# A change to a kernel

A Trainium2 kernel in raw Bass. Each change is traced through the code before it is run; then its result is given, and at the end why.

## The inputs

From the reference program:

~~~python
D_MODEL = 1024
BATCH = 1
SEQ = 512
DEPTH = 2
HEAD_DIM = 64
N_EVEN = (DEPTH + 1) // 2
N_ODD = DEPTH // 2
NORM_EPS = 1e-6
D_FF = ((8 * D_MODEL // 3 + 255) // 256) * 256
POOL_WINDOWS = (2, 4, 8, 16)
POOL_GROUPS = len(POOL_WINDOWS)
POOL_WIDTH = D_MODEL // 4
POOL_GC = POOL_WIDTH // POOL_GROUPS
ATTN_Q_HEADS = (3 * D_MODEL // 4) // HEAD_DIM
ATTN_KV_HEADS = ATTN_Q_HEADS // 3
GQA_GROUP = ATTN_Q_HEADS // ATTN_KV_HEADS
WINDOW = 128
ATTN_BLOCK = 128
ROPE_THETA = 10000.0
EVEN_IN = POOL_WIDTH + (ATTN_Q_HEADS + 2 * ATTN_KV_HEADS) * HEAD_DIM
EVEN_MIX = POOL_WIDTH + ATTN_Q_HEADS * HEAD_DIM
CONV_CH = D_MODEL // 2
CONV_K = 31
SSM_INNER = D_MODEL
SSM_HEAD_DIM = 64
SSM_HEADS = SSM_INNER // SSM_HEAD_DIM
SSM_GROUPS = 4
SSM_STATE = 128
SSM_CONV = 4
SSM_CHUNK = 128
SSM_XBC = SSM_INNER + 2 * SSM_GROUPS * SSM_STATE
ODD_IN = 2 * CONV_CH + SSM_INNER + SSM_XBC + 2 * SSM_HEADS
ODD_MIX = CONV_CH + SSM_INNER
GRID_W = 64
Q_BLOCK = 128
EPS = 1e-6
def setup_inputs(seed=0):
    out = dict(first_inputs(seed))
    for name, value in second_inputs(seed + 1).items():
        if name != "x":
            out[name + "_2"] = value
    return out
def setup_inputs(seed=0):
    import zlib
    import numpy as np
    out = dict(_drawn_inputs(seed))
    spreads = {}
    factors = {'ev_sink': 8.0,
     'cv_ln_b': 4.383,
     'ssm_conv_b': 2.782,
     'q_norm_g_2': 7.412,
     'k_norm_g_2': 7.501,
     'q_a_norm_g_2': 5.779}
    for name, (base, spread) in spreads.items():
        noise = np.random.default_rng([zlib.crc32(name.encode()), seed]).standard_normal(out[name].shape)
        drawn = base * np.exp(spread * noise) if base else spread * noise
        out[name] = jnp.asarray(drawn.astype(out[name].dtype))
    for name, factor in factors.items():
        out[name] = (out[name] * factor).astype(out[name].dtype)
    return out
~~~

## The kernel

This version passes the check below. Parts that the changes do not touch are left out, as marked.

~~~python
from contextlib import ExitStack
import concourse.bass as bass
import numpy as np
from concourse import mybir
P = 128
S = 512
D = 1024
KD = D // P
F = 2816
NF = F // P
EPS = 1e-6
RING = 6
AHEAD = 5
HALF = S // 2
# ... lines 15 to 17 left out
PIECES = 4
# ... lines 19 to 24 left out
STAT, SPREAD = 5, 6
# ... lines 26 to 29 left out
HD = 64
# ... lines 31 to 43 left out
QR, KR = 3, 2
# ... lines 45 to 50 left out
class Counts:
    def __init__(self):
        self.blocks = 0
        self.tiles = 0
# ... lines 55 to 57 left out
        self.norms = 0
        self.xr = 0
        self.xn = 0
# ... lines 61 to 66 left out
    def copy(self):
        k = Counts()
        k.blocks, k.tiles, k.hidden, k.sums, k.squares = self.blocks, self.tiles, self.hidden, self.sums, self.squares
        k.norms, k.xr, k.xn, k.units, k.heads = self.norms, self.xr, self.xn, self.units, self.heads
# ... lines 71 to 75 left out
class Chain:
    def __init__(self, eng, sem):
        self.eng, self.sem, self.n = eng, sem, 0
    def step(self, ins):
        self.n += 1
        ins.then_inc(self.sem, 1)
        return self.n
    def link(self, ins):
        self.eng.wait_ge(self.sem, self.step(ins))
def build(nc, t, stop=99):
    with ExitStack() as ctx:
        def sb(name, shape, dt=F32):
            return ctx.enter_context(nc.sbuf_tensor(name, shape, dt))
        def sem(name):
            return ctx.enter_context(nc.semaphore(name))
# ... lines 91 to 98 left out
        w_raw, = over("w_lo", ("w_raw", [P, RING, 1024], F32))
        w_lo = sb("w_lo", [P, RING, 1024], F32R)
        w_hi = sb("w_hi", [P, RING, 1024], F32R)
        ident = sb("ident", [P, P])
        meancol = sb("meancol", [P, 6])
        gains = sb("gains", [P, 20, KD])
# ... lines 105 to 107 left out
        tmp = sb("tmp", [P, 2, S])
# ... lines 109 to 134 left out
        o_sum, o_product = sqsum[:], tmp[:]
# ... lines 136 to 149 left out
        with ExitStack() as same:
            scores = [same.enter_context(nc.psum_tensor(f"scores{i}", [P, 2, S], F32)) for i in range(2)]
        bank = [ctx.enter_context(nc.psum_tensor(f"bank{i}", [P, S], F32)) for i in range(8)]
        gains_loaded, x_loaded = sem("gains_loaded"), [sem(f"x_loaded{i}") for i in range(PIECES)]
        pool_made, dve_made = sem("pool_made"), sem("dve_made")
        w_loaded = [sem(f"w_loaded{i}") for i in range(RING)]
        w_rounded, w_rest = sem("w_rounded"), sem("w_rest")
        blocks_done, acc_drained = sem("blocks_done"), sem("acc_drained")
        silu_done, hh_done, hl_done = sem("silu_done"), sem("hh_done"), sem("hl_done")
        y_squared, sum_used = sem("y_squared"), sem("sum_used")
        dve_step = sem("dve_step")
        x_ready, x_squared = sem("x_ready"), sem("x_squared")
        squares_added, c_added = sem("squares_added"), sem("c_added")
        squares_summed, std_ready = sem("squares_summed"), sem("std_ready")
        h_ready = sem("h_ready")
        rstd_ready, spread_ready = sem("rstd_ready"), sem("spread_ready")
# ... lines 166 to 171 stand in the diff
        scores_ready, rowmax_ready, probs_ready = sem("scores_ready"), sem("rowmax_ready"), sem("probs_ready")
        sums_inverted, probs_scaled = sem("sums_inverted"), sem("probs_scaled")
        turned_a, turned_b, copied_a, copied_b = sem("turned_a"), sem("turned_b"), sem("copied_a"), sem("copied_b")
        attended, head_rounded, head_split = sem("attended"), sem("head_rounded"), sem("head_split")
        a_ready, glu_done, xbc_done, z_done = sem("a_ready"), sem("glu_done"), sem("xbc_done"), sem("z_done")
        xbc_convolved, conv_tap, conv_added, conv_product = (
            sem(n) for n in ("xbc_convolved", "conv_tap", "conv_added", "conv_product"))
        dt_arg, dt_exp, dt_log, steps_ready = sem("dt_arg"), sem("dt_exp"), sem("dt_log"), sem("steps_ready")
        parts_ready = sem("parts_ready")
        centered, normed, g_silu, g_rounded, g_split = (sem(n) for n in ("centered", "normed", "g_silu", "g_rounded", "g_split"))
        cb_summed, cb_copied = sem("cb_summed"), sem("cb_copied")
        xbc_drained, xbc_begun, g_made = sem("xbc_drained"), sem("xbc_begun"), sem("g_made")
        conv_made, conv_copied = sem("conv_made"), sem("conv_copied")
        decays_spread, exps_ready, weighted = sem("decays_spread"), sem("exps_ready"), sem("weighted")
        scanned, pair_read, gated = sem("scanned"), sem("pair_read"), sem("gated")
        up_done, rstd2_ready, cn_ready = sem("up_done"), sem("rstd2_ready"), sem("cn_ready")
        gate_ready, merged, merged_rounded, merged_split = (sem(n) for n in ("gate_ready", "merged", "merged_rounded", "merged_split"))
# ... lines 189 to 193 left out
        def drained(n):
            return ACCS + n + 1
        widths = []
        rounded = [0]
        def half(h):
            return slice(h * HALF, (h + 1) * HALF)
        def load(sp, g, src):
            if g >= RING:
                sp.wait_ge(blocks_done, block_done(g - RING))
            sp.dma_start(w_raw[:, g % RING, 0:src.shape[1]], src).then_inc(w_loaded[g % RING], 16)
        def round_to(act, n):
            for g in range(rounded[0], min(n, len(widths))):
                act.wait_ge(w_loaded[g % RING], (g // RING + 1) * 16)
                act.activation(w_hi[:, g % RING, 0:widths[g]], w_raw[:, g % RING, 0:widths[g]], ACT.Copy)\
                   .then_inc(w_rounded, 1)
                rounded[0] = g + 1
        def round_ahead(act, g):
            round_to(act, g + AHEAD + 1)
        def rest_block(pool, g):
            slot, width = g % RING, widths[g]
            pool.wait_ge(w_rounded, g + 1)
            for at in range(0, width, PIECE):
                part = slice(at, min(at + PIECE, width))
                ins = pool.tensor_tensor(w_lo[:, slot, part], w_raw[:, slot, part], w_hi[:, slot, part].bitcast(F32), ALU.subtract)
            ins.then_inc(w_rest, 1)
        def three(pe, out, slot, k, hi, lo, first, last):
            wh, wl = w_hi[:, slot, k * P:(k + 1) * P], w_lo[:, slot, k * P:(k + 1) * P]
            pe.matmul(out, wh, hi, start=first, stop=False)
            pe.matmul(out, wh, lo, start=False, stop=False)
            return pe.matmul(out, wl, hi, start=False, stop=last)
        def products(pe, out, slot, hi, lo, first, last):
            for k in range(len(hi)):
                mm = three(pe, out, slot, k, hi[k], lo[k], first and k == 0, last and k == len(hi) - 1)
            mm.then_inc(blocks_done, 1)
        def sum_squares(pe, src, first, mean=0, to=STAT):
            for n in range(4):
                mm = pe.matmul(bank[to][:, n:n + 1], src[:, n * P:(n + 1) * P], meancol[:, mean:mean + 1],
                               start=first and n == 0, stop=True, skip_group_check=True)
            mm.then_inc(squares_summed, 1)
        def spread(pe, c, to=SPREAD):
            pe.wait_ge(rstd_ready, c.norms + 1)
            for n in range(4):
                mm = pe.transpose(bank[to][:, n * P:(n + 1) * P], stat[:, 1, n:n + 1].to_broadcast([P, P]), ident[:])
            mm.then_inc(spread_ready, 1)
# ... lines 238 to 240 left out
        def rstd(dve, c):
            dve.wait_ge(std_ready, c.at("std") + 1)
            dve.reciprocal(stat[:, 1, 0:4], stat[:, 0, 0:4]).then_inc(rstd_ready, 1)
            dve.wait_ge(spread_ready, c.norms + 1)
# ... lines 245 to 254 left out
        def post_spread_pe(pe, e, h):
            pe.wait_ge(rstd_ready, e.norms + 1 + h)
            for n in (2 * h, 2 * h + 1):
                mm = pe.transpose(bank[SPREAD + h][:, (n - 2 * h) * P:(n - 2 * h + 1) * P],
                                  stat[:, 1, n:n + 1].to_broadcast([P, P]), ident[:])
            mm.then_inc(spread_ready, 1)
# ... lines 261 to 264 left out
        def post_rstd_dve(dve, e, h):
            dve.wait_ge(std_ready, e.at("std") + 1 + h)
            dve.reciprocal(stat[:, 1, 2 * h:2 * h + 2], stat[:, 0, 2 * h:2 * h + 2]).then_inc(rstd_ready, 1)
        def post_end(c):
            c.norms += 2
            c.add("std", 2)
            c.squares += 2
        def tail_pe(pe, k, e, parts):
            T, g = k.tiles, k.blocks
            for h in range(2):
                pe.wait_ge(acc_drained, acc_free(T + h))
                n = 0
                for b, (hi, lo) in enumerate(parts):
                    if h == 0:
                        pe.wait_ge(w_rest, g + b + 1)
                    for q in range(len(hi)):
# ... lines 281 to 284 left out
                        mm = three(pe, bank[(T + h) % ACCS][:, 0:HALF], (g + b) % RING, q, hi[q][:, half(h)], lo[q][:, half(h)],
# ... lines 286 to 293 left out
        def tail_square_act(act, c, e, h, y=None):
            if y is not None:
                act.wait_ge(acc_drained, drained(e.tiles - 2 + h))
                src = y[:, KD - 1, half(h)]
            else:
                act.wait_ge(*((half_done, e.at("half")) if h == 0 else (blocks_done, block_done(e.blocks - 1))))
                src = bank[(e.tiles - 2 + h) % ACCS][:, 0:HALF]
            act.activation(sq[:, 1, half(h)], src, ACT.Square).then_inc(y_squared, 1)
        def tail_copy_dve(dve, e, h, y, added):
            src = bank[(e.tiles - 2 + h) % ACCS][:, 0:HALF]
            if added:
                dve.wait_ge(*((half_done, e.at("half")) if h == 0 else (blocks_done, block_done(e.blocks - 1))))
                dve.tensor_tensor(y[:, KD - 1, half(h)], y[:, KD - 1, half(h)], src, ALU.add).then_inc(acc_drained, 1)
            else:
                dve.wait_ge(y_squared, e.at("ysq") - 1 + h)
                dve.tensor_copy(y[:, KD - 1, half(h)], src).then_inc(acc_drained, 1)
        def grow_dve(dve, ch, e, gain, y, added, short, low):
            tail_copy_dve(dve, e, 0, y, added)
            post_rstd_dve(dve, e, 0)
            at = {}
            def scaled(i):
                h, k = divmod(i, KD)
                if i % KD == 0:
                    dve.wait_ge(spread_ready, e.norms + 1 + h)
                if i >= 4:
                    dve.wait_ge(x_ready, e.xr + i - 3)
                at[i] = ch.step(dve.scalar_tensor_tensor(
                    out=tmp[:, i // 2 % 2, half(i % 2)], in0=y[:, k, half(h)], scalar=gains[:, gain, k:k + 1],
                    in1=bank[SPREAD + h][:, 0:HALF], op0=ALU.mult, op1=ALU.mult))
            scaled(0)
            for i in range(2 * KD):
                h, k = divmod(i, KD)
                dve.wait_ge(dve_step, at[i])
                dve.tensor_tensor(x[:, k, half(h)], x[:, k, half(h)], tmp[:, i // 2 % 2, half(i % 2)], ALU.add)\
                   .then_inc(x_ready, 1)
                if i == (3 if added or short else 5):
                    tail_copy_dve(dve, e, 1, y, added)
                if i == (5 if short else 6):
                    post_rstd_dve(dve, e, 1)
                    dve.wait_ge(acc_drained, drained(e.tiles - 1))
                if i + 1 < 2 * KD:
# ... lines 335 to 340 stand in the diff
            c = e.copy()
            if prev is not None:
                post_end(c)
            def low(i):
                h, k = divmod(i, KD)
                dve.wait_ge(xh_ready, c.xn + i + 1)
                dve.scalar_tensor_tensor(out=xl[:, k, half(h)], in0=x[:, k, half(h)], scalar=gains[:, gain, k:k + 1],
                                         in1=xh[:, k, half(h)].bitcast(F32), op0=ALU.mult, op1=ALU.subtract)\
                   .then_inc(xl_ready, 1)
            if prev is None:
                for i in range(2 * KD):
                    low(i)
            else:
                grow_dve(dve, ch, e, *prev, low)
            dve.wait_ge(x_squared, c.at("sq") + 2 * KD)
            for k in range(1, KD):
                ins = dve.tensor_tensor(sqsum[:], work[:, 0, :] if k == 1 else sqsum[:], work[:, k, :], ALU.add)
                if k < KD - 1:
                    ch.link(ins)
                else:
                    ins.then_inc(x_added, 1)
            rstd(dve, c)
            ch.link(dve.tensor_copy(factor, bank[SPREAD][:]))
        def pre_act(act, e, gain, first, y=None, short=False):
            c, L = e.copy(), e.blocks
            if not first:
# ... lines 367 to 371 left out
            for i in range(2 * KD):
                h, k = divmod(i, KD)
                if first:
                    act.wait_ge(x_loaded[i // (2 * KD // PIECES)], 16)
                else:
                    act.wait_ge(x_ready, e.xr + i + 1)
                act.activation(xh[:, k, half(h)], x[:, k, half(h)], ACT.Copy, scale=gains[:, gain, k:k + 1])\
                   .then_inc(xh_ready, 1)
                act.activation(work[:, k, half(h)], x[:, k, half(h)], ACT.Square).then_inc(x_squared, 1)
                if i == (1 if short else 3) and not first:
# ... lines 382 to 388 stand in the diff
                if i == 2 * KD - 3:
                    round_to(act, L + FIRST)
            round_to(act, L + RING)
            std(act, c, 1)
        def pre_pe(pe, e, first, opened):
            B, T = e.blocks, e.tiles
            c = e.copy()
            if not first:
# ... lines 397 to 403 stand in the diff
                    out, slot = bank[(T + j) % ACCS][:, half(h)], (B + j) % RING
                    pe.matmul(out, w_hi[:, slot, k * P:(k + 1) * P], xh[:, k, half(h)], start=k == 0, stop=False)
                    pe.matmul(out, w_lo[:, slot, k * P:(k + 1) * P], xh[:, k, half(h)], start=False, stop=False)
            def low(i, tiles):
                h, k = divmod(i, KD)
                pe.wait_ge(xl_ready, c.xn + i + 1)
                for j in tiles:
                    out, slot = bank[(T + j) % ACCS][:, half(h)], (B + j) % RING
# ... lines 412 to 418 stand in the diff
                    post_spread_pe(pe, e, 1)
                pe.wait_ge(xh_ready, c.xn + i + 1)
                high(i, range(opened))
                for j in lows(i):
                    low(j, range(opened))
            for j in range(opened, FIRST):
                pe.wait_ge(acc_drained, acc_free(T + j))
                pe.wait_ge(w_rest, B + j + 1)
                for k in range(KD):
# ... lines 428 to 436 left out
        def pre_end(c, first):
            if not first:
                post_end(c)
                c.xr += 2 * KD
            c.norms += 1
# ... lines 442 to 445 left out
            c.xn += 2 * KD
        def square(act, c, k, src):
            if k >= 2:
                act.wait_ge(squares_added, c.at("added") + max(1, k - 2))
            act.activation(sq[:, k % 2, :], src[:, k, :], ACT.Square).then_inc(x_squared, 1)
        def add_squares(pool, c, n=KD):
            for k in range(1, n):
                pool.wait_ge(x_squared, c.at("sq") + k + 1)
                if k >= 2:
                    pool.wait_ge(squares_added, c.at("added") + k - 1)
                pool.tensor_tensor(sqsum[:], sq[:, 0, :] if k == 1 else sqsum[:], sq[:, k % 2, :], ALU.add)\
                    .then_inc(squares_added, 1)
        def norm_dve(dve, c, src, gain):
            rstd(dve, c)
            def scaled(k):
                if k >= 2:
                    dve.wait_ge(xl_ready, c.xn + k - 1)
                dve.scalar_tensor_tensor(
                    out=tmp[:, k % 2, :], in0=src[:, k, :], scalar=gain(k),
                    in1=bank[SPREAD][:], op0=ALU.mult, op1=ALU.mult).then_inc(xn_ready, 1)
            scaled(0)
            for k in range(KD):
                if k + 1 < KD:
                    scaled(k + 1)
                dve.wait_ge(xh_ready, c.xn + k + 1)
                dve.tensor_tensor(xl[:, k, :], tmp[:, k % 2, :], xh[:, k, :].bitcast(F32), ALU.subtract)\
                   .then_inc(xl_ready, 1)
            dve.wait_ge(xl_ready, c.xn + KD)
        def norm_end(c):
            c.norms += 1
            c.add("std", 1)
            c.add("sq", KD)
            c.add("added", KD - 1)
            c.squares += 1
            c.xn += KD
            c.add("xnr", KD)
        def y_act(act, c, m, y):
            act.wait_ge(sum_used, c.sums + m + 1)
            act.wait_ge(acc_drained, drained(c.tiles + m))
# ... lines 485 to 487 left out
        def tail_act(act, c, last, nblk):
            round_to(act, last + 1 + min(RING - nblk, FIRST - 1))
# ... lines 490 to 497 left out
        def out_end(c):
# ... lines 499 to 501 left out
            c.add("half", 1)
# ... lines 503 to 510 left out
        def ffn_pe(pe, c, e):
            B, T = c.blocks, c.tiles
            for j in range(FIRST, 2 * NF):
                pe.wait_ge(acc_drained, acc_free(T + j))
                pe.wait_ge(w_rest, B + j + 1)
# ... lines 516 to 527 left out
        def ffn_act(act, c, e):
            B, T, H = c.blocks, c.tiles, c.hidden
            for n in range(NF):
                for j in (2 * n, 2 * n + 1):
                    round_ahead(act, B + j)
                act.wait_ge(acc_drained, drained(T + 2 * n))
# ... lines 534 to 539 left out
        def ffn_dve(dve, ch, c):
            B, T, H = c.blocks, c.tiles, c.hidden
            for n in range(NF):
# ... lines 543 to 550 left out
                dve.wait_ge(acc_drained, drained(T + 2 * n + 1))
                dve.tensor_tensor(h[:, n % 2, :], h[:, n % 2, :], sig[:, n % 2, :], ALU.mult).then_inc(h_ready, 1)
                dve.wait_ge(hh_done, H + n + 1)
                dve.tensor_tensor(hl[:, n, :], h[:, n % 2, :], hh[:, n, :].bitcast(F32), ALU.subtract).then_inc(hl_done, 1)
# ... lines 555 to 563 left out
        def stream_sp(sp, g, arr, n, at=None, then=None):
# ... lines 565 to 568 left out
        def stream_pool(pool, g, n):
            for j in range(n):
                rest_block(pool, g + j)
        def xs_of(hi, lo, n, first=0):
            return [hi[:, first + k, :] for k in range(n)], [lo[:, first + k, :] for k in range(n)]
        def take_block(pe, c):
            g = c.blocks
            pe.wait_ge(w_rest, g + 1)
# ... lines 577 to 584 left out
        def out_pe(pe, c, e, parts, first=0):
            for m in range(first, KD - 1):
# ... lines 587 to 589 left out
        def out_act(act, c, nblk, g0, y, done=0):
            load_sqrt(act)
            for m in range(KD - 1):
                for b in range(nblk):
                    if nblk * m + b >= done:
                        round_to(act, min(g0 + nblk * m + b + AHEAD + 1, g0 + nblk * (KD - 1) + RING))
# ... lines 596 to 648 left out
        def attend_dve(dve, ch, c, units, turned):
            n = len(units)
            for s in range(n + BEHIND + 3):
                if s < n:
# ... lines 653 to 658 left out
                    if u["nsink"] is not None:
                        ch.link(dve.scalar_tensor_tensor(out=r[:, 2:4], in0=r[:, 0:2], scalar=-u["scale"], in1=u["nsink"],
                                                         op0=ALU.mult, op1=ALU.min))
                        dve.tensor_tensor(r[:, 6:8], r[:, 2:4], u["nsink"], ALU.subtract).then_inc(rowmax_ready, 1)
# ... lines 663 to 681 left out
                if 0 <= e < n and e % 4 == 3:
                    u, hd = units[e], c.heads + e // 4
                    dve.wait_ge(head_rounded, hd + 1)
                    dve.tensor_tensor(u["lo"], bank[HEADS[hd % 2]][:], u["hi"].bitcast(F32), ALU.subtract)\
                       .then_inc(head_split, 1)
        def attend_act(act, c, units, turned):
            n = len(units)
            for s in range(n + BEHIND + 2):
# ... lines 690 to 696 left out
                if s < n:
# ... lines 698 to 704 left out
                    for side in range(2):
                        scale = u["scale"] if u["col"] is None else stat[:, 0, u["col"] + side:u["col"] + side + 1]
                        ins = act.activation(pbuf[:, g % 4, side, 0:u["keys"]], scores[g % 2][:, side, 0:u["keys"]], ACT.Exp,
                                             bias=r[:, 2 + side:3 + side], scale=scale,
                                             accum_out=r[:, 4 + side:5 + side])
                    ins.then_inc(probs_ready, 1)
# ... lines 711 to 726 left out
        def even_units():
            units = []
            for j, pair in enumerate(EVEN_PAIRS):
                keys = pair[0] // 3 // 2
                for n in range(NB):
                    lo, hi = max(n - 1, 0), min(n + 1, NB - 1)
                    halves = (slice(0, HD), slice(HD, P))
                    units.append(dict(
                        q=[[e_qk[half, 2 + j, n * P:(n + 1) * P]] for half in halves],
                        k=[[e_qk[half, keys, lo * P:(hi + 1) * P]] for half in halves],
                        keys=(hi - lo + 1) * P, scale=HD ** -0.5, col=None, n=n, nsink=e_nsink[:, j, :],
                        masks=[((m - lo) * P, mask) for m, mask in ((n - 1, 0), (n + 1, 1)) if lo <= m <= hi],
                        v=[[e_v[:, keys, m * P + half.start:m * P + half.stop] for m in range(lo, hi + 1)] for half in halves],
                        hi=m_hi[:, 2 + j, :], lo=m_lo[:, 2 + j, :]))
            return units
        even_turned = [tmp, e_u[:, :, 0:S]]
# ... lines 743 to 760 left out
        def even_pe(pe, c, e):
            k = Counts()
            k.blocks = c.blocks + FIRST
            for n, (kind, i) in list(enumerate(EVEN_ORDER))[FIRST:]:
# ... lines 765 to 768 left out
                elif kind == "turn":
                    pe.wait_ge(acc_drained, acc_free(tile))
                    pe.wait_ge(acc_drained, drained(c.tiles + EVEN_ORDER.index(("val", i))))
# ... lines 772 to 784 left out
            pe.wait_ge(acc_drained, drained(c.tiles + len(EVEN_ORDER) - 1))
# ... lines 786 to 795 left out
            def pooled_part():
                pe.wait_ge(pool_split, 2)
                pe.wait_ge(w_rest, B + OPEN)
# ... lines 799 to 806 left out
        def even_act(act, c):
            g = c.blocks
            for n, (kind, i) in enumerate(EVEN_ORDER):
# ... lines 810 to 816 left out
                if kind == "grp":
                    act.wait_ge(acc_drained, drained(c.tiles + n))
                    act.activation(m_hi[:, i, :], tmp[:, i, :], ACT.Copy).then_inc(pool_rounded, 1)
# ... lines 820 to 823 left out
        def even_dve(dve, ch, c):
# ... lines 825 to 830 left out
            def tables():
                for q in range(2):
                    ch.link(dve.tensor_tensor(e_tab[:, q * S:(q + 1) * S], e_tab[:, q * S:(q + 1) * S], bank[SPREAD][:], ALU.mult))
            side = c.at("side")
            def pools(i):
                dve.wait_ge(acc_drained, drained(c.tiles + 1))
# ... lines 837 to 846 left out
                dve.tensor_tensor(e_pw[:, i, :], e_pw[:, i, :], u[:, 8:8 + S], ALU.subtract).then_inc(pooled, 1)
            for n, (kind, i) in enumerate(EVEN_ORDER):
# ... lines 849 to 861 left out
                elif kind == "rot":
# ... lines 863 to 866 left out
                    dve.tensor_tensor(tmp[:, i % 2, :], src, e_tab[:, S:2 * S], ALU.mult).then_inc(acc_drained, 1)
                    dve.wait_ge(acc_drained, drained(c.tiles + n))
                    dve.tensor_tensor(e_qk[:, i - 2, :], e_qk[:, i - 2, :], tmp[:, i % 2, :], ALU.add)\
                       .then_inc(rotated, 1)
                elif kind == "grp":
# ... lines 872 to 874 left out
                    dve.tensor_scalar(tmp[:, i, :], src, e_small[:, i:i + 1], None, ALU.mult).then_inc(acc_drained, 1)
                    dve.wait_ge(pool_rounded, i + 1)
                    dve.tensor_tensor(m_lo[:, i, :], tmp[:, i, :], m_hi[:, i, :].bitcast(F32), ALU.subtract)\
# ... lines 878 to 888 left out
            dve.wait_ge(acc_drained, drained(c.tiles + len(EVEN_ORDER) - 1))
# ... lines 890 to 898 left out
        TURNS = {s: [(q, half)] for half, first in ((0, 0), (1, 12)) for q, s in enumerate(range(first, first + 4))}
# ... lines 900 to 905 left out
        DWC = 5
# ... lines 907 to 916 left out
        def odd_pool(pool, c):
# ... lines 918 to 933 left out
            pool.wait_ge(acc_drained, drained(c.tiles + len(ORDER_ODD) - 1))
# ... lines 935 to 969 left out
        def odd_pe(pe, c, e):
# ... lines 971 to 990 left out
            pe.wait_ge(acc_drained, drained(T - 1))
# ... lines 992 to 999 left out
            for s in range(n + SCAN + 1):
# ... lines 1001 to 1023 left out
                elif s == VAR_AT:
                    pe.wait_ge(squares_added, c.at("added") + CONV_T - 1)
# ... lines 1026 to 1060 left out
            pe.wait_ge(w_rest, B + 4)
            for k4 in range(CONV_T):
                pe.wait_ge(g_split, k4 + 1)
                if k4 == 2:
                    pe.wait_ge(squares_added, k.at("added") + KD - 1)
# ... lines 1066 to 1069 left out
            for k8 in range(KD):
                pe.wait_ge(xl_ready, c.xn + k8 + 1)
# ... lines 1072 to 1080 left out
        def odd_act(act, c):
# ... lines 1082 to 1089 left out
            for at, (kind, n) in enumerate(ORDER_ODD):
# ... lines 1091 to 1104 left out
                if n < 2 * CONV_T and n % 2 == 1:
                    i = n // 2
                    act.wait_ge(acc_drained, drained(T + n))
# ... lines 1108 to 1113 left out
                elif n > 2 * CONV_T + 16:
                    i = n - 2 * CONV_T - 17
                    act.wait_ge(acc_drained, drained(T + at))
# ... lines 1117 to 1155 left out
            for i in range(CONV_T):
# ... lines 1157 to 1165 left out
                act.activation(g_hi[:, i, :], tmp[:, i % 2, :], ACT.Copy).then_inc(g_rounded, 1)
            std(act, y_k, 1)
            for j in range(KD):
                act.wait_ge(xn_ready, c.at("xnr") + j + 1)
                act.activation(xh[:, j, :], tmp[:, j % 2, :], ACT.Copy).then_inc(xh_ready, 1)
            k.tiles = T + len(ORDER_ODD)
            out_act(act, k, 2, B + LAST, o_y, 1)
        def odd_dve(dve, ch, c):
# ... lines 1174 to 1184 left out
            def tap():
# ... lines 1186 to 1190 left out
                ins = conv(dve, i, j, bank[DWC + i][:])
                if j == TAPS[-1]:
                    ins.then_inc(conv_made, 1)
# ... lines 1194 to 1197 left out
            for at, (kind, n) in enumerate(ORDER_ODD):
                src = bank[(T + at) % ACCS]
                if kind == "ta":
                    dve.wait_ge(side_done, side + 1)
                    dve.tensor_copy(o_at, src[:, 0:P]).then_inc(acc_drained, 1)
                    dve.wait_ge(acc_drained, drained(T + at))
                    dve.scalar_tensor_tensor(out=o_bt, in0=o_at, scalar=-1.0, in1=o_at, op0=ALU.mult, op1=ALU.min).then_inc(dt_arg, 1)
                    continue
                if kind == "tb":
# ... lines 1207 to 1209 left out
                    dve.wait_ge(acc_drained, drained(T + at))
# ... lines 1211 to 1219 left out
                    dve.tensor_tensor(o_r3[64:96, :], Bq, o_part[:], ALU.subtract).then_inc(parts_ready, 1)
                    continue
                if kind == "tc":
                    dve.wait_ge(side_done, side + 3)
                    dve.wait_ge(dt_log, 1)
                    dve.tensor_tensor(o_nr[:].rearrange("p a b -> p (a b)"), o_ln, src[:, 0:P], ALU.subtract).then_inc(acc_drained, 1)
                    continue
                dve.wait_ge(blocks_done, block_done(B + n))
                if n < 2 * CONV_T:
# ... lines 1229 to 1231 left out
                    if n % 2:
                        dve.wait_ge(glu_done, i + 1)
                        ins = dve.tensor_tensor(o_g[:, i, :], o_g[:, i, :], work[:, i % 2, :], ALU.mult)
                        if i < CONV_T - 1:
                            ch.link(ins)
                        else:
                            ins.then_inc(g_made, 1)
# ... lines 1239 to 1241 left out
                if n < 2 * CONV_T + 16:
                    i = n - 2 * CONV_T
                    if i >= 2:
                        dve.wait_ge(xbc_done, i - 1)
                        dve.sem_inc(acc_drained, 1)
# ... lines 1247 to 1254 left out
                    for j, (a, b, d) in ((0, (2, S, -2)), (1, (1, S, -1)), (3, (0, S - 1, 1))):
# ... lines 1256 to 1258 left out
                        ins = dve.scalar_tensor_tensor(out=o[:, a:b], in0=src[:, a + d:b + d], scalar=w(j), in1=o[:, a:b],
# ... lines 1260 to 1262 left out
                        else:
                            ins.then_inc(xbc_convolved, 1)
                elif n == 2 * CONV_T + 16:
                    dve.wait_ge(xbc_done, 16)
                    dve.sem_inc(acc_drained, 2)
                    dve.tensor_tensor(A, src[0:32, :], factor[0:32, :], ALU.mult).then_inc(acc_drained, 1)
                    dve.wait_ge(acc_drained, drained(T + at))
# ... lines 1270 to 1296 left out
            for s in range(n + SCAN + 1):
# ... lines 1298 to 1300 left out
                elif s in (MEAN_AT + 4, MEAN_AT + 5):
                    dve.wait_ge(spread_ready, c.norms + 1)
                    for i in (0, 1) if s == MEAN_AT + 4 else (2, 3):
                        dve.tensor_tensor(o_cv[:, i, :], o_cv[:, i, :], bank[1][:], ALU.subtract).then_inc(centered, 1)
# ... lines 1305 to 1307 left out
                elif s in (VAR_AT + 4, VAR_AT + 5):
                    dve.wait_ge(spread_ready, c.norms + 2)
# ... lines 1310 to 1319 left out
                for q, half in TURNS.get(s, ()):
                    dve.wait_ge(cb_summed, staged + 1)
                    dve.tensor_copy(o_xt[:, q, half * S:(half + 1) * S], bank[staged % 2][:]).then_inc(cb_copied, 1)
# ... lines 1323 to 1337 left out
            for i in range(CONV_T):
                dve.wait_ge(g_rounded, i + 1)
                dve.tensor_tensor(g_lo[:, i, :], tmp[:, i % 2, :], g_hi[:, i, :].bitcast(F32), ALU.subtract)\
# ... lines 1341 to 1343 left out
            k.norms += 2
# ... lines 1345 to 1351 left out
        CQ, KV, GK, GQ = 0, 1, 2, 3
# ... lines 1353 to 1366 left out
        def grouped_units():
            halves = (slice(0, HD), slice(HD, P))
            return [dict(q=[[b_qk[half, j, n * P:(n + 1) * P]] for half in halves], k=[[b_qk[half, 4, :]] for half in halves],
                         keys=S, col=8 * j + 2 * n, n=n, nsink=None, masks=[],
                         v=[[b_va[:, m * P + half.start:m * P + half.stop] for m in range(4)] for half in halves],
# ... lines 1372 to 1383 left out
        mix2_turned = [tmp, b_turned]
# ... lines 1385 to 1399 left out
        def mix2_end(c):
# ... lines 1401 to 1408 left out
            c.xn += QR + KR
# ... lines 1410 to 1426 left out
        def mix2_pe(pe, c, e):
# ... lines 1428 to 1448 left out
            for kind, i in ORDER2:
# ... lines 1450 to 1459 left out
                elif kind == "turn":
                    pe.wait_ge(acc_drained, acc_free(tile))
                    pe.wait_ge(acc_drained, drained(c.tiles + TILES2.index(("va", 0))))
# ... lines 1463 to 1477 left out
                elif kind in ("rot", "rotkr", "rotup"):
# ... lines 1479 to 1482 left out
                    pe.wait_ge(acc_drained, drained(c.tiles + TILES2.index(made)))
                    pe.wait_ge(tables_loaded, 48 + 32 * (c.at("tables") + 1))
                    pe.matmul(out, turn, src, start=True, stop=True).then_inc(side_done, 1)
                elif kind in ("upr", "upn"):
                    u = UPS2.index((kind, i))
                    pe.wait_ge(acc_drained, acc_free(tile))
                    if u == 0:
                        pe.wait_ge(xl_ready, c.xn + QR + KR)
                    if u % 2 == 0:
                        up_slot = take_block(pe, k)
                    for q in range(QR):
                        at = (u % 2 * QR + q) * P
                        wh, wl = w_hi[:, up_slot, at:at + P], w_lo[:, up_slot, at:at + P]
# ... lines 1496 to 1499 left out
                elif kind == "kn":
# ... lines 1501 to 1503 left out
                    for q in range(KR):
                        at = (i * KR + q) * P
                        wh, wl = w_hi[:, kn_slot, at:at + P], w_lo[:, kn_slot, at:at + P]
# ... lines 1507 to 1510 left out
                else:
# ... lines 1512 to 1515 left out
                    for q in range(KR):
                        wh, wl = (w[:, vb_slot, q * S:(q + 1) * S] for w in (w_hi, w_lo))
# ... lines 1518 to 1521 left out
            pe.wait_ge(acc_drained, drained(c.tiles + len(TILES2) - 1))
# ... lines 1523 to 1529 left out
            for m in range(KD):
# ... lines 1531 to 1536 left out
                for q, (hi, lo) in enumerate(((ya_hi, ya_lo), (yb_hi, yb_lo))):
                    pe.wait_ge(acc_drained, acc_free(k.tiles))
                    out = bank[k.tiles % ACCS][:]
                    for j in range(4):
                        at = (4 * q + j) * P
                        wh, wl = w_hi[:, slot, at:at + P], w_lo[:, slot, at:at + P]
# ... lines 1543 to 1550 left out
        def mix2_act(act, c, layer):
# ... lines 1552 to 1554 left out
            for kind, i in ORDER2:
# ... lines 1556 to 1564 left out
                if kind in ("qk", "cq", "kv"):
                    q = NORMS2.index((kind, i))
                    act.wait_ge(acc_drained, drained(T + n))
# ... lines 1568 to 1571 left out
                elif kind == "spread" and i >= RAWS:
                    for q in range(QR if i == RAWS else KR):
                        j = q if i == RAWS else QR + q
                        if q == (QR if i == RAWS else KR) - 1:
                            act.wait_ge(acc_drained, drained(T + n))
                        else:
                            act.wait_ge(cn_ready, (QR + KR - 2) * c.at("tables") + (q if i == RAWS else QR - 1 + q) + 1)
                        act.activation(c_hi[:, j, :], tmp[:, j % 2, :], ACT.Copy).then_inc(xh_ready, 1)
# ... lines 1580 to 1583 left out
            for m in range(KD):
                for q in range(2):
                    round_ahead(act, g)
                    g += 1
                    act.wait_ge(acc_drained, drained(T + 4 * m + q))
# ... lines 1589 to 1596 left out
        def mix2_dve(dve, ch, c):
# ... lines 1598 to 1600 left out
            xn = c.xn
            n, lins = -1, 0
            for kind, i in ORDER2:
                if kind == "add":
                    first, many = (0, QR) if i == CQ else (QR, KR)
                    dve.wait_ge(x_squared, c.at("sq") + first + many)
                    for q in range(first + 1, first + many):
                        ins = dve.tensor_tensor(b_sq(first), b_sq(first), b_sq(q), ALU.add)
                        if q < first + many - 1:
                            ch.link(ins)
                    ins.then_inc(c_added, 1)
# ... lines 1612 to 1646 left out
                elif kind == "spread":
# ... lines 1648 to 1650 left out
                    for q in range(many):
                        j = q if i == RAWS else QR + q
                        if j >= 2:
                            dve.wait_ge(xl_ready, xn + j - 1)
                        dve.scalar_tensor_tensor(out=tmp[:, j % 2, :], in0=c_raw[:, j, :], scalar=b_small[:, 2 + j:3 + j],
                                                 in1=src[:], op0=ALU.mult, op1=ALU.mult)\
                           .then_inc(acc_drained if q == many - 1 else cn_ready, 1)
                        dve.wait_ge(xh_ready, xn + j + 1)
                        dve.tensor_tensor(c_lo[:, j, :], tmp[:, j % 2, :], c_hi[:, j, :].bitcast(F32), ALU.subtract)\
                           .then_inc(xl_ready, 1)
                    dve.wait_ge(xl_ready, xn + j + 1)
# ... lines 1662 to 1698 left out
            for m in range(KD):
# ... lines 1700 to 1708 left out
                dve.wait_ge(acc_drained, drained(T + 4 * m + 3))
                dve.tensor_tensor(work[:, 2, :], work[:, 2, :], work[:, 3, :], ALU.add).then_inc(merged, 1)
                dve.wait_ge(merged_rounded, G + m + 1)
                dve.tensor_tensor(mm_lo[:, m, :], work[:, 2, :], mm_hi[:, m, :].bitcast(F32), ALU.subtract)\
# ... lines 1713 to 1742 left out
        def ffn2_act(act, c, e):
            B, T, H = c.blocks, c.tiles, c.hidden
            for part in range(2):
                for j in range(NH):
                    round_ahead(act, B + j)
                    act.wait_ge(acc_drained, drained(T + j))
# ... lines 1749 to 1762 left out
        def ffn2_dve(dve, ch, c):
            B, T, H = c.blocks, c.tiles, c.hidden
            for part in range(2):
                for j in range(NH):
# ... lines 1767 to 1772 left out
                    dve.tensor_tensor(hl2[:, j, :], h[:, j % 2, :], hh2[:, j, :].bitcast(F32), ALU.subtract)\
# ... lines 1774 to 1805 left out
        def _(sp):
            c = Counts()
            sp.dma_start(gains[:], t["gains"]).then_inc(gains_loaded, 16)
            for n, (kind, i) in enumerate(PHASES):
                pre_end(c, n == 0)
                if kind == "ffn":
                    ffn_sp(sp, c, i)
                elif kind == "even":
                    even_sp(sp, c)
                elif kind == "odd":
                    odd_sp(sp, c)
                elif kind == "mix2":
                    mix2_sp(sp, c, i)
                else:
                    ffn2_sp(sp, c, i)
# ... lines 1821 to 1827 stand in the diff
        def _(pool):
            c = Counts()
            pool.memset(ident[:], 0.0).then_inc(pool_made, 1)
            pool.wait_ge(pool_made, 1)
            pool.affine_select(out=ident[:], in_=ident[:], compare_op=ALU.not_equal, fill=1.0, base=0,
                               pattern=[[-1, P]], channel_multiplier=1).then_inc(pool_made, 1)
            for n, (kind, i) in enumerate(PHASES):
                pre_end(c, n == 0)
                e = ended(kind, c)
                if kind == "odd":
                    odd_pool(pool, c)
                elif kind in ("even", "mix2"):
                    before = 12 + AHEAD if kind == "even" else len(LINS2) + 4 + AHEAD
# ... lines 1841 to 1849 stand in the diff
            pe.wait_ge(pool_made, 2)
            pe.wait_ge(dve_made, 6)
            for n, (kind, i) in enumerate(PHASES):
                pre_pe(pe, c, n == 0, OPEN)
                pre_end(c, n == 0)
                e = ended(kind, c)
                if kind == "ffn":
                    ffn_pe(pe, c, e)
                elif kind == "even":
                    even_pe(pe, c, e)
# ... lines 1860 to 1863 left out
                else:
                    ffn2_pe(pe, c, e)
                c = e
            post_sums_pe(pe, c, 1)
            post_spread_pe(pe, c, 1)
        @block.scalar
        def _(act):
            c = Counts()
            for i in range(PIECES):
# ... lines 1873 to 1879 stand in the diff
                pre_end(c, n == 0)
                e = ended(kind, c)
                if kind == "ffn":
                    ffn_act(act, c, e)
                elif kind == "even":
                    even_act(act, c)
                elif kind == "odd":
                    odd_act(act, c)
                elif kind == "mix2":
# ... lines 1889 to 1891 left out
                prev = y_b if kind == "ffn2" else None
                c = e
            tail_square_act(act, c, c, 0, prev)
            post_std_act(act, c, 0)
            tail_square_act(act, c, c, 1, prev)
            post_std_act(act, c, 1)
        @block.vector
        def _(dve):
            c = Counts()
            ch = Chain(dve, dve_step)
            dve.sem_inc(acc_drained, ACCS)
            dve.sem_inc(hl_done, 2)
            dve.sem_inc(sum_used, 2)
            for n, width in enumerate((D, CONV_T * P, QR * P, KR * P)):
                dve.memset(meancol[:, n:n + 1], 1.0 / width).then_inc(dve_made, 1)
            ch.link(dve.memset(meancol[:, 4:6], 0.0))
            dve.memset(meancol[0:HD, 4:5], 1.0 / HD).then_inc(dve_made, 1)
            dve.memset(meancol[HD:P, 5:6], 1.0 / HD).then_inc(dve_made, 1)
# ... lines 1910 to 1915 stand in the diff
                pre_end(c, n == 0)
                if kind == "ffn":
                    ffn_dve(dve, ch, c)
                elif kind == "even":
                    even_dve(dve, ch, c)
                elif kind == "odd":
                    odd_dve(dve, ch, c)
                elif kind == "mix2":
                    mix2_dve(dve, ch, c)
                else:
# ... lines 1926 to 1932 stand in the diff
def columns(v):
    return v.reshape(-1, P).T
def even_table():
    f = np.float32
    inv = (f(1.0) / (f(10000.0) ** (np.arange(0, HD, 2, dtype=f) / f(HD)))).astype(f)
    ang = (inv[np.arange(P) % 32][:, None] * np.arange(S, dtype=f)[None]).astype(f)
    q, j = np.arange(P)[:, None], np.arange(P)[None]
    mask = np.concatenate([np.where(j >= q, 0, NEG), np.zeros((P, P)), np.where(j <= q, 0, NEG)], 1)
    s = np.arange(S)
# ... lines 1942 to 1944 left out
def rotation(n, width, first=0):
    r = np.zeros((n, n), np.float32)
    for p in range(first, n):
        low = (p - first) % width < width // 2
        r[p + (width // 2 if low else -width // 2), p] = -1 if low else 1
    return r
def second_table():
    f = np.float32
    row, col = np.repeat(np.arange(S // 64), 64).astype(f), np.tile(np.arange(64), S // 64).astype(f)
    def angles(dim):
        half = dim // 2
        inv = (f(10000.0) ** (-np.arange(0, half, 2, dtype=f) / f(half))).astype(f)
# ... lines 1957 to 1961 left out
def lay_out(a):
# ... lines 1963 to 1970 left out
    r["gains"] = np.ascontiguousarray(np.concatenate(g).reshape(20, KD, P).transpose(2, 0, 1))
# ... lines 1972 to 1979 left out
    for g in range(4):
        half = slice(g % 2 * HD, g % 2 * HD + HD)
        wg[half, g // 2, half] = a["ev_pool_w"][0, g]
# ... lines 1983 to 2006 left out
    ins, ups, kvs, gates, outs, smalls, fup, fdown = ([] for _ in range(8))
    for i in range(2):
        w = a["w_in_2"][i]
        kr = np.tile(w[:, 1408:1440], (1, 4))
        ins.append(tiles_of(np.concatenate([w[:, 768:1408], w[:, 512:640], w[:, a_cols], kr, w[:, 640:768]], 1)))
# ... lines 2012 to 2027 left out
    for name, parts in (("b_in", ins), ("b_up", ups), ("b_kv", kvs), ("b_gates", gates), ("b_out", outs),
# ... lines 2029 to 2042 left out
~~~

## The check

Each version is built for the chip and then run in the instruction-level simulator with its race detector on. The run must end, and the outputs must be finite and agree with the reference within bounds. A version can fail by a data race, a semaphore race, a deadlock, NaN or inf, wrong values, a read of memory that it has not written, or a refusal by the build. The simulator fills memory that was never written with NaN and refuses most reads of bytes that still belong to an earlier tile.

## Change 1, to the kernel above

~~~diff
--- before.py
+++ after.py
@@ -166,6 +166,7 @@
         xn_ready, xh_ready, xl_ready = sem("xn_ready"), sem("xh_ready"), sem("xl_ready")
         half_done, x_added = sem("half_done"), sem("x_added")
         stored = sem("stored")
+        second_rest, x_scaled, x_pooled = sem("second_rest"), sem("x_scaled"), sem("x_pooled")
         side_done, raw_copied, rotated = sem("side_done"), sem("raw_copied"), sem("rotated")
         tables_loaded, odd_loaded = sem("tables_loaded"), sem("odd_loaded")
         pooled, pool_rounded, pool_split = sem("pooled"), sem("pool_rounded"), sem("pool_split")
@@ -335,6 +336,38 @@
                     scaled(i + 1)
                 for j in lows(i):
                     low(j)
+        def last_dve(dve, e, gain, y, added):
+            tail_copy_dve(dve, e, 0, y, added)
+            post_rstd_dve(dve, e, 0)
+            def scaled(i):
+                h, k = divmod(i, KD)
+                if i % KD == 0:
+                    dve.wait_ge(spread_ready, e.norms + 1 + h)
+                if i >= 4:
+                    dve.wait_ge(*((x_ready, e.xr + i // 2 - 1) if i % 2 else (x_pooled, i // 2 - 1)))
+                dve.scalar_tensor_tensor(out=tmp[:, i // 2 % 2, half(i % 2)], in0=y[:, k, half(h)], scalar=gains[:, gain, k:k + 1],
+                                         in1=bank[SPREAD + h][:, 0:HALF], op0=ALU.mult, op1=ALU.mult).then_inc(x_scaled, 1)
+            scaled(0)
+            for i in range(2 * KD):
+                h, k = divmod(i, KD)
+                if i + 1 < 2 * KD and i != KD - 1:
+                    scaled(i + 1)
+                if i % 2:
+                    dve.wait_ge(x_scaled, i + 1)
+                    dve.tensor_tensor(x[:, k, half(h)], x[:, k, half(h)], tmp[:, i // 2 % 2, half(i % 2)], ALU.add)\
+                       .then_inc(x_ready, 1)
+                if i == 3:
+                    tail_copy_dve(dve, e, 1, y, added)
+                if i == 6:
+                    post_rstd_dve(dve, e, 1)
+                    dve.wait_ge(acc_drained, drained(e.tiles - 1))
+                if i == KD - 1:
+                    scaled(i + 1)
+        def last_pool(pool, e):
+            for i in range(0, 2 * KD, 2):
+                h, k = divmod(i, KD)
+                pool.wait_ge(x_scaled, i + 1)
+                pool.tensor_tensor(x[:, k, half(h)], x[:, k, half(h)], tmp[:, i // 2 % 2, half(i % 2)], ALU.add).then_inc(x_pooled, 1)
         def lows(i):
             return [j for j in (i - 1, i) if j >= 0 and (j < i) == (j % KD < KD - 1)]
         def pre_dve(dve, ch, e, gain, prev):
@@ -382,7 +415,7 @@
                     tail_square_act(act, c, e, 1, y)
                 if i == (3 if short else 5) and not first:
                     post_std_act(act, e, 1)
-                if i == 1:
+                if i == (3 if first else 1):
                     round_to(act, L + OPEN)
                 if i == KD:
                     round_to(act, L + (FIRST if first else FIRST - 1))
@@ -397,7 +430,8 @@
                 post_end(c)
             for j in range(opened):
                 pe.wait_ge(acc_drained, acc_free(T + j))
-            pe.wait_ge(w_rest, B + opened)
+            if not first:
+                pe.wait_ge(w_rest, B + opened)
             def high(i, tiles):
                 h, k = divmod(i, KD)
                 for j in tiles:
@@ -412,7 +446,17 @@
                     mm = pe.matmul(out, w_hi[:, slot, k * P:(k + 1) * P], xl[:, k, half(h)], start=False, stop=k == KD - 1)
                     if i == 2 * KD - 1:
                         mm.then_inc(blocks_done, 1)
-            for i in range(2 * KD):
+            STEP = 2 * KD // PIECES
+            for piece, tiles in ((0, (0, 1)), (1, (0, 1)), (0, (2,)), (1, (2,)), (2, (0, 1, 2)), (3, (0, 1, 2))) if first else ():
+                for j in tiles:
+                    if piece == 0:
+                        pe.wait_ge(w_rest, B + j + 1)
+                    for i in range(piece * STEP, (piece + 1) * STEP):
+                        pe.wait_ge(xh_ready, c.xn + i + 1)
+                        high(i, [j])
+                    for i in range(piece * STEP, (piece + 1) * STEP):
+                        low(i, [j])
+            for i in range(0 if first else 2 * KD):
                 if i == SUMS_B and not first:
                     post_sums_pe(pe, e, 1)
                 if i == SPREAD_B and not first:
@@ -1821,7 +1865,7 @@
                 END[kind](c)
             for i in range(2 * KD):
                 h, k = divmod(i, KD)
-                sp.wait_ge(x_ready, c.xr + i + 1)
+                sp.wait_ge(*((x_ready, c.xr + i // 2 + 1) if i % 2 else (x_pooled, i // 2 + 1)))
                 sp.dma_start(t["out"][:, k, half(h)], x[:, k, half(h)]).then_inc(stored, 16)
             sp.wait_ge(stored, 16 * 2 * KD)
         @block.gpsimd
@@ -1841,9 +1885,16 @@
                     stream_pool(pool, c.blocks, before)
                     attend_pool(pool, c, even_units() if kind == "even" else grouped_units() + latent_units())
                     stream_pool(pool, c.blocks + before, e.blocks - c.blocks - before)
+                elif n == 0:
+                    rest_block(pool, 0)
+                    pool.wait_ge(second_rest, 1)
+                    pool.wait_ge(w_rest, 1)
+                    pool.sem_inc(w_rest, 1)
+                    stream_pool(pool, 2, e.blocks - 2)
                 else:
                     stream_pool(pool, c.blocks, e.blocks - c.blocks)
                 c = e
+            last_pool(pool, c)
         @block.tensor
         def _(pe):
             c = Counts()
@@ -1873,7 +1924,7 @@
                 h, q = divmod(i, PIECES // 2)
                 piece = slice(q * KD // 2, (q + 1) * KD // 2)
                 act.dma_start(x[:, piece, half(h)], t["x"][:, piece, half(h)]).then_inc(x_loaded[i], 16)
-            round_to(act, 3)
+            round_to(act, 2)
             prev = None
             for n, (kind, i) in enumerate(PHASES):
                 pre_act(act, c, ROWS[kind, i], n == 0, prev, n > 0 and PHASES[n - 1][0] in SHORT)
@@ -1910,6 +1961,10 @@
             dve.wait_ge(gains_loaded, 16)
             for r in (1, 5, 7, 11):
                 ch.link(dve.tensor_scalar(gains[:, r, :], gains[:, r, :], 0.5, None, ALU.mult))
+            dve.wait_ge(w_rounded, 2)
+            for at in (0, S):
+                ins = dve.tensor_tensor(w_lo[:, 1, at:at + S], w_raw[:, 1, at:at + S], w_hi[:, 1, at:at + S].bitcast(F32), ALU.subtract)
+            ins.then_inc(second_rest, 1)
             prev = None
             for n, (kind, i) in enumerate(PHASES):
                 pre_dve(dve, ch, c, ROWS[kind, i], prev)
@@ -1926,7 +1981,7 @@
                     ffn2_dve(dve, ch, c)
                 END[kind](c)
                 prev = ROWS[kind, i] + 1, {"odd": o_y, "ffn2": y_b}.get(kind, y), kind == "ffn2", kind in SHORT
-            grow_dve(dve, ch, c, *prev, lambda i: None)
+            last_dve(dve, c, *prev[:3])
 def tiles_of(w):
     K, N = w.shape
     return np.ascontiguousarray(w.reshape(K // P, P, N // P, P).transpose(2, 1, 0, 3).reshape(N // P, P, K))
~~~

### Trace

1. The diff in order.
- New semaphores `second_rest`, `x_scaled`, `x_pooled`.
- New `last_dve` and `last_pool`: the final residual add is split, odd steps on DVE (`x_ready`) and even steps on Pool (`x_pooled`), through `tmp`, `y`, `x` and banks `SPREAD`, `SPREAD+1`.
- `pre_act`: the `L + OPEN` rounding moves to i=3 when first.
- `pre_pe`: the up-front `w_rest` wait applies only when not first.
- `pre_pe`: a piece-ordered matmul schedule for the first phase; the old loop becomes `range(0 if first else 2 * KD)`.
- SP output waits alternate between two semaphores.
- Pool phase 0: block 0, then a bump of `w_rest` for block 1, then blocks from 2. `last_pool` runs at the end.
- ACT rounds 2 blocks up front instead of 3.
- DVE splits block 1 into `w_lo`.
- The tail calls `last_dve`.

2. Does the Pool `n == 0` branch run at all? It is reached only if phase 0 is none of odd, even, mix2. `PHASES` is left out. The halved gain rows `(1, 5, 7, 11)` fit post rows of ffn phases, with row 1 belonging to phase 0, and `ROWS[kind, i] + 1` is the post row. Phase 0 reads as ffn, so block 1 is not subtracted twice.

3. Block 1's rest. `w_raw` comes from `over("w_lo", ...)`, which reads as an overlay, so the subtraction is in place. DVE waits `w_rounded` 2. ACT's rounding of block 1 waited `w_loaded[1]` 16 first, so raw and `w_hi` slot 1 are complete. DVE writes columns 0:512 and 512:1024, each element from its own address. Block 1 has `KD * P` = 1024 columns, so the two trips cover it. `second_rest` sits on the second instruction; DVE is strict FIFO, so the first is done too.

4. Can `w_rest` be met by the wrong increment? Pool: `rest_block(pool, 0)` gives 1, then waits for `second_rest` 1 and `w_rest` 1, then `sem_inc` gives 2. The Trainium skill's PSUM page warns that a sequencer increment does not wait for engine work still in flight; here `pool.wait_ge(w_rest, 1)` makes block 0's increment land first. Block 2's instruction is issued afterwards and gives 3. Total is 2 + (e.blocks − 2) = e.blocks, so later bases hold. PE's `w_rest` 2 implies DVE's write through Pool's wait. Block 7 reloads slot 1 only after `blocks_done` of block 1, which follows PE's reads.

5. Startup cycle? SP loads blocks 0 to 5 with no wait. ACT issues the x pieces, rounds blocks 0 and 1, then runs i=0..3 needing, of the x pieces, only `x_loaded[0]`, then rounds to `OPEN`. The old up-front `round_to(act, 3)` and the new tile list both fit OPEN = 3. DVE waits `gains_loaded` and `w_rounded` 2, neither of which needs PE or Pool. Pool needs `second_rest` from DVE. No cycle appears.

6. First-phase matmuls: KD = 8, PIECES = 4, STEP = 4. Tiles 0 and 1: piece 0 covers i=0..3 (half 0, k 0..3), piece 1 covers i=4..7 (half 0, k 4..7). Tile 2 then does the same two. Piece 2 is i=8..11 (half 1, k 0..3) and piece 3 ends at i=15. Each (i, j) occurs once. Waits for `w_rest` at piece 0 are 1, 2, 3.

7. Does a start flag destroy a partial sum? `start=k == 0` fires at i=0 and i=8. By the skill's PSUM page it clears `has_written` across the whole bank. At i=8 of tile j, half 0 of that bank already finished with `low(7, [j])`, so only bits of a finished half are cleared. Tiles use separate banks. After the first matmul of high 0, high 0..3, low 0..3, high 4..7 all add onto set bits. `blocks_done` is raised at i=15 for tiles 0, 1, 2 in order.

8. Operand waits. `xh_ready` c.xn+i+1 precedes each `high`; `low` waits `xl_ready` itself. For tile 2 these are already met. The `acc_drained` waits over `range(opened)` remain ahead. When first, the old loop is `range(0)`; otherwise `range(16)`, as before. The later tiles from `opened` keep their own waits.

9. Final add, `tmp` reuse. Step i uses slot `i // 2 % 2`, half `i % 2`, so i collides with i−4. i=4 waits `x_pooled` 1, the add of step 0. i=5 waits `x_ready` base+1, the add of step 1. i=8 waits `x_pooled` 3, step 4. i=15 waits base+6, the sixth odd step, 11. All exact.

10. Adds. Trip 0 issues `scaled(1)`. Trip 1 issues `scaled(2)`, waits `x_scaled` 2, adds. Trip 6 issues `scaled(7)`. Trip 7 waits `x_scaled` 8, adds, then issues `scaled(8)`. Trip 15 waits 16. Pool takes i=0,2,..,14 on `x_scaled` 1,3,..,15. Only DVE increments it, and it is unused earlier. Even i touches even k and odd i odd k, so Pool and DVE write disjoint rows of `x`. Both Pool operands are SBUF.

11. Is `y[:, 7, half 0]` safe at `scaled(7)`? With `added`, the ACT square waits `drained(e.tiles - 2)`, which is `tail_copy_dve` for h=0; `std_ready` and then `spread_ready` follow it. For h=1 the copy is at trip 3, and `drained(e.tiles - 1)` is awaited at trip 6, before `scaled(8)`.

12. Could the tail block? The h=1 square needs the trip 3 copy. That needs `scaled(4)`, which needs Pool's step 0, which needs `x_scaled` 1. Trip 6 waits `std_ready` for h=1; `scaled(8)` waits for PE's second spread, which needs the trip 6 reciprocal. That reciprocal is issued before it, so nothing waits on itself. Dropping the short flag changes only placement.

13. PSUM: DVE reads bank 6 during h=0 while PE's second spread writes bank 7, which DVE reads only after `spread_ready` norms+2.

14. Earlier readers of `x` against Pool's new write: in `pre_dve` the DVE reads precede `x_scaled` on its FIFO. ACT's squares were awaited by DVE through `x_squared`, and its `xh` copies through `xh_ready`. Pool's wait inherits these.

15. SP: i=0 waits `x_pooled` 1, i=1 waits `c.xr`+1, i=14 `x_pooled` 8, i=15 `c.xr`+8. The totals are 8 and 8, so the stores end at 256.

16. No fault was found. The riskiest new access is DVE's in-place write of `w_lo` slot 1 read by PE, closed by `pool.wait_ge(second_rest, 1)` before the bump of `w_rest`. The remaining doubt is in omitted constants such as `OPEN` and `PHASES`. The forecast is a pass.

Verdict before the run: it passes the check (chance of passing: 85 in 100).

### Result

The version passed the check. It also gave the right result on a Trainium2 chip.

## Why change 1 passed

A near version failed with a semaphore race:

~~~text
SemaphoreRace: Pool (I-1240) increments semaphore 114:w_rest from 1 to 2 and is not ordered after PE (I-4342)'s wait for it >= 1, which can be met by Pool (I-1238) (incremented it to 1) and also by this update: on hardware the wait may pass after either.
~~~

From that version to this one:

~~~diff
--- before.py
+++ after.py
@@ -1889,4 +1889,5 @@
                     rest_block(pool, 0)
                     pool.wait_ge(second_rest, 1)
+                    pool.wait_ge(w_rest, 1)
                     pool.sem_inc(w_rest, 1)
                     stream_pool(pool, 2, e.blocks - 2)
~~~

The easiest place to break is the hand-made count on `w_rest`. DVE now writes block 1's `w_lo`, so Pool stands in for it with `pool.sem_inc(w_rest, 1)`, while PE newly waits `pe.wait_ge(w_rest, B + j + 1)`, that is for 1, 2 and 3 in turn.

The near version had only `pool.wait_ge(second_rest, 1)` before the bump. That orders it after DVE's block 1, not after Pool's own block 0. The message names the two updates: I-1238 takes `w_rest` to 1 (likely the last piece of `rest_block(pool, 0)`) and I-1240 takes it to 2 (likely the bump). PE's wait for >= 1 could be met by either. The Trainium skill's PSUM page gives the reason: the sequencer waits only for dispatch of earlier instructions, not their completion. The bump could therefore release PE while block 0's subtraction is still writing; that outcome on a chip was not run.

The differing line, `pool.wait_ge(w_rest, 1)`, holds the bump until block 0's increment has landed. Value 1 then means block 0 and value 2 means block 1 as well. Block 2's pieces are issued after the bump, so 3 follows. The rule comes from the message and that skill page.

The trace in hindsight. The forecast was right. Step 4 decided it: it named the sequencer increment, the wait on 1 that closes it, and the total 2 + (e.blocks − 2) = e.blocks. Recounted: `scaled(15)` waits base + 6, the sixth odd add, step 11; the stores end at 16 × 16 = 256; the piece list gives each tile all sixteen i once.

Step 16 picked block 1's read, closed by `second_rest`, as the riskiest; the near run shows block 0's was the exposed one, already covered by step 4. Step 2 inferred the first phase from the halved gain rows, step 3 the overlay from the name `over`, and step 5 took the order of SP's loads from left-out lines. The pass and the chip run settle the doubt over `OPEN` and `PHASES` as far as the outcome goes.

To carry over. When a sequencer increment stands in for one unit of a counted semaphore and a consumer waits for each single value, check that the issuing queue is first ordered, by a wait or an explicit drain, after its own earlier engine instruction's increment on that semaphore, or that the stand-in is ordered after the consumer's wait for that earlier increment.
